# A change to a kernel

A Trainium2 kernel in raw Bass. Each change is traced through the code before it is run; then its result is given, and at the end why.

## The inputs

From the reference program:

~~~python
D_MODEL = 1024
BATCH = 1
SEQ = 1024
DEPTH = 1
DEC_BATCH = 8
DEC_SEQ = 4
PAST_LEN = 2048
PAGE_SIZE = 128
N_META = 16
RET_HEADS = 4
RET_DK = 128
RET_DV = 128
RET_CHUNK = 128
MLA_HEADS = 4
Q_LORA = 384
KV_LORA = 256
QK_NOPE = 128
QK_ROPE = 64
V_DIM = 128
D_FF = 2816
CONV_W = 3
ATTN_BLOCK = 128
ROPE_THETA = 10000.0
EPS = 1e-6
RET_W = RET_HEADS * RET_DV
MLA_W = MLA_HEADS * V_DIM
MIX_W = RET_W + MLA_W
SOFTMAX_SCALE = (QK_NOPE + QK_ROPE) ** -0.5
IN_WIDTHS = (RET_HEADS * RET_DK, RET_HEADS * RET_DK, RET_W, RET_W, Q_LORA, KV_LORA, QK_ROPE)
IN_W = sum(IN_WIDTHS)
IN_SPLITS = tuple(int(s) for s in np.cumsum(IN_WIDTHS)[:-1])
kernel_name = 'hybrid_retention_mla_convffn_step'
_drawn_inputs = setup_inputs
def setup_inputs(seed: int = 0) -> dict:
    key = jax.random.key(seed)
    ks = jax.random.split(key, 24)
    n_pages = PAST_LEN // PAGE_SIZE
    n_used = DEC_BATCH * n_pages
    n_pool = n_used + n_used // 4
    def nrm(k, shape, scale=1.0):
        return jax.random.normal(k, shape, jnp.float32) * scale
    page_table = jax.random.permutation(ks[6], n_pool)[:n_used].reshape(DEC_BATCH, n_pages).astype(jnp.int32)
    return {
        'x_prompt': nrm(ks[0], (BATCH, SEQ, D_MODEL)),
        'x_sample': nrm(ks[1], (DEC_BATCH, DEC_SEQ, D_MODEL)),
        'cache_kv_latent': nrm(ks[2], (DEPTH, n_pool, PAGE_SIZE, KV_LORA)),
        'cache_k_rope': nrm(ks[3], (DEPTH, n_pool, PAGE_SIZE, QK_ROPE)),
        'state_retention': nrm(ks[4], (DEPTH, DEC_BATCH, RET_HEADS, RET_DK, RET_DV), 0.3),
        'state_ffn_conv': nrm(ks[5], (DEPTH, DEC_BATCH, CONV_W - 1, 2 * D_FF)),
        'page_table': page_table,
        'meta_tokens': nrm(ks[7], (N_META, D_MODEL)),
        'g_mix': 1.0 + nrm(ks[8], (DEPTH, D_MODEL), 0.01),
        'w_in': nrm(ks[9], (DEPTH, D_MODEL, IN_W), D_MODEL ** -0.5),
        'g_q': 1.0 + nrm(ks[10], (DEPTH, Q_LORA), 0.01),
        'w_uq': nrm(ks[11], (DEPTH, Q_LORA, MLA_HEADS * (QK_NOPE + QK_ROPE)), Q_LORA ** -0.5),
        'g_kv': 1.0 + nrm(ks[12], (DEPTH, KV_LORA), 0.01),
        'w_uk': nrm(ks[13], (DEPTH, KV_LORA, MLA_HEADS, QK_NOPE), KV_LORA ** -0.5),
        'w_uv': nrm(ks[14], (DEPTH, KV_LORA, MLA_HEADS, V_DIM), KV_LORA ** -0.5),
        'w_out': nrm(ks[15], (DEPTH, MIX_W, D_MODEL), MIX_W ** -0.5),
        'g_ffn': 1.0 + nrm(ks[16], (DEPTH, D_MODEL), 0.01),
        'w_up': nrm(ks[17], (DEPTH, D_MODEL, 2 * D_FF), D_MODEL ** -0.5),
        'conv_w': nrm(ks[18], (DEPTH, CONV_W, 2 * D_FF), CONV_W ** -0.5),
        'conv_b': nrm(ks[19], (DEPTH, 2 * D_FF), 0.01),
        'w_down': nrm(ks[20], (DEPTH, D_FF, D_MODEL), D_FF ** -0.5),
        'g_final': 1.0 + nrm(ks[21], (D_MODEL,), 0.01),
    }
def setup_inputs(seed=0):
    import zlib
    import numpy as np
    out = dict(_drawn_inputs(seed))
    spreads = {}
    factors = {'cache_k_rope': 4.216,
     'g_mix': 3.979,
     'g_q': 8.0,
     'g_kv': 5.921,
     'g_ffn': 5.739,
     'conv_b': 8.0,
     'g_final': 5.492}
    for name, (base, spread) in spreads.items():
        noise = np.random.default_rng([zlib.crc32(name.encode()), seed]).standard_normal(out[name].shape)
        drawn = base * np.exp(spread * noise) if base else spread * noise
        out[name] = __import__('jax').numpy.asarray(drawn.astype(out[name].dtype))
    for name, factor in factors.items():
        out[name] = (out[name] * factor).astype(out[name].dtype)
    return out
~~~

## The kernel

This version passes the check below. Parts that the changes do not touch are left out, as marked.

~~~python
from contextlib import ExitStack, contextmanager
import numpy as np
import concourse.bass as bass
from concourse import mybir
F32 = mybir.dt.float32
F32R = mybir.dt.float32r
I32 = mybir.dt.int32
# ... lines 8 to 13 stand in the diff
DEC_B, DEC_T, META, SEQ = 8, 4, 16, 1024
NS = DEC_B * DEC_T
T0 = NS + META
TOK = T0 + SEQ
PROMPT0 = NS
TP = META + SEQ
NT = 1 + SEQ // P
H, DK = 4, 128
QL, KVL, RO = 384, 256, 64
QK = DK + RO
F = 2816
NF = F // P
PAST, PAGE = 2048, 128
NPAGE = PAST // PAGE
EPS = 1e-6
SCALE = float(QK) ** -0.5
GAMMA = [1.0 - 2.0 ** (-5 - h) for h in range(H)]
SCRATCH = {}
MASKED = -1.0e30
COLS = [(0, 358), (358, 358), (716, 356)]
def col0(j):
    return 0 if j == 0 else T0 + P * (j - 1)
def rows(j):
    return T0 if j == 0 else P
class Kit:
    def __init__(self, nc, whole):
        self.nc = nc
        self.whole = whole
        self.phase_sems = None
    def sb(self, ctx, name, shape, dt=F32):
        return ctx.enter_context(self.nc.sbuf_tensor("s_" + name, list(shape), dt))
    def ps(self, ctx, name, banks):
        return ctx.enter_context(self.nc.psum_tensor("p_" + name, [P, banks, 512], F32))
    def sem(self, name):
        if self.phase_sems is None:
            return self.whole.enter_context(self.nc.semaphore(name))
        handle = self.nc.alloc_semaphore(name=name)
        self.phase_sems.append(handle)
        return handle
    @contextmanager
    def phase(self):
# ... lines 55 to 59 left out
        for n in nums:
            if spans and spans[-1][1] == n:
                spans[-1][1] = n + 1
            else:
                spans.append([n, n + 1])
# ... lines 65 to 71 left out
def split_product(pe, out, hi_w, lo_w, hi_x, lo_x, first, last):
    pe.matmul(out, hi_w, hi_x, start=first, stop=False)
    pe.matmul(out, hi_w, lo_x, start=False, stop=False)
    return pe.matmul(out, lo_w, hi_x, start=False, stop=last)
def store_rows(eng, j, sample_dst, prompt_dst, src, sem):
    n = 0
    if j == 0:
        eng.dma_start(sample_dst[0:NS, :], src[0:NS]).then_inc(sem, 16)
        eng.dma_start(prompt_dst[0:META, :], src[NS:T0]).then_inc(sem, 16)
        n = 2
    else:
        r = META + P * (j - 1)
# ... lines 84 to 86 left out
class NormTurn:
# ... lines 88 to 101 left out
    def bank(self, j, b):
# ... lines 103 to 135 left out
    def hi(self, act, j):
        n, c0 = rows(j), col0(j)
        for b in range(2):
            act.wait_ge(self.turned, 2 * j + b + 1)
            act.activation(self.xh[:, 4 * b:4 * b + 4, c0:c0 + n], self.bank(j, b), ACT.Copy).then_inc(self.hi_out, 1)
    def lo(self, dve, j):
        n, c0 = rows(j), col0(j)
        for b in range(2):
            dve.wait_ge(self.hi_out, 2 * j + b + 1)
            dve.tensor_tensor(self.xl[:, 4 * b:4 * b + 4, c0:c0 + n], self.bank(j, b),
# ... lines 146 to 150 left out
def input_projection(kit, x, t, load_x, ident, xh, xl, gkv_row, gq_row, spill, outs):
    nc = kit.nc
    with ExitStack() as c:
# ... lines 154 to 202 left out
        for i in range(total):
            g, j = divmod(i, NT)
            slot_issued[i % 3] += (5 if j == 0 else 3) if GROUPS[g][0] == "kv" else 1
            issued.append(slot_issued[i % 3])
# ... lines 207 to 215 left out
        with nc.Block() as block:
            @block.sync
            def _(sp):
# ... lines 219 to 230 left out
                for i in range(total):
# ... lines 232 to 242 left out
                    n, c0 = rows(j), col0(j)
# ... lines 244 to 323 left out
            def _(dve):
                def rotate(i, z, heads, d, tab, a, b):
                    n = z.shape[0]
                    half = d // 2
                    cos = tab[0:n, 0, :].unsqueeze(1).to_broadcast([n, heads, d])
                    dve.tensor_tensor(a, z, cos, ALU.mult)
                    for to, of in ((0, half), (half, 0)):
                        sin = tab[0:n, 1, to:to + half].unsqueeze(1).to_broadcast([n, heads, half])
                        m = dve.tensor_tensor(b[:, :, to:to + half], z[:, :, of:of + half], sin, ALU.mult)
# ... lines 333 to 375 left out
            def _(pe):
# ... lines 377 to 379 left out
                for i in range(total):
# ... lines 381 to 389 left out
                    c0 = col0(j)
# ... lines 391 to 398 left out
def retention(kit, t, spill, state_in, state_out_p, state_out_s, ident, mh, ml):
    nc = kit.nc
    NZ = 4
    with ExitStack() as c:
# ... lines 403 to 420 left out
        score_b = kit.ps(c, "rt_score", 1)
# ... lines 422 to 426 left out
        S = {n: kit.sem("rt_" + n) for n in (
            "tables", "old", "eps_set", "turned", "q_out", "k_out", "scored", "kept", "out_done", "state_done",
            "summed", "rooted", "inverted", "scaled", "gated", "back", "hi_out", "lo_out", "state_set",
# ... lines 430 to 434 left out
        with nc.Block() as block:
            @block.sync
            def _(sp):
                def load(j):
                    for i, nm in enumerate(names):
                        sp.dma_start(zt[0:rows(j), j % NZ, i, :], spill[nm][col0(j):col0(j) + rows(j), :]
# ... lines 441 to 470 left out
            def _(act):
# ... lines 472 to 491 left out
                def hi_part(j):
                    n, c0 = rows(j), col0(j)
# ... lines 494 to 505 left out
            def _(dve):
                dve.wait_ge(S["tables"], 32)
                def k_part(j):
                    dve.wait_ge(S["turned"], 2 * j + 2)
                    if j >= 2:
                        dve.wait_ge(S["scored"], j - 1)
                    n = rows(j)
                    dve.tensor_copy(kf[:, j % 2, :, 0:n], heads(turn_b[:, 1, :])[:, :, 0:n]).then_inc(S["k_out"], 1)
                def keep_part(j):
                    n = rows(j)
                    dve.wait_ge(S["scored"], j + 1)
                    if j >= 2:
                        dve.wait_ge(S["out_done"], j - 1)
                    dve.tensor_tensor(pt[0:n, j % 2, :, 0:n], heads(score_b[0:n, 0, :])[:, :, 0:n],
# ... lines 520 to 532 left out
                def gate_part(j):
# ... lines 534 to 539 left out
                    dve.tensor_tensor(og[0:n, j % 2], heads(out_b[0:n, j % 2, :]),
                                      rs[0:n, j, :].unsqueeze(2).to_broadcast([n, H, DK]), ALU.mult
                                      ).then_inc(S["scaled"], 1)
                    dve.wait_ge(S["scaled"], j + 1)
                    dve.tensor_tensor(og[0:n, j % 2], og[0:n, j % 2], heads(zt[0:n, j % NZ, 3, :]), ALU.mult
                                      ).then_inc(S["gated"], 1)
                def lo_part(j):
                    n, c0 = rows(j), col0(j)
# ... lines 548 to 581 left out
            def _(pe):
# ... lines 583 to 603 left out
                for j in range(NT):
# ... lines 605 to 609 left out
                    for h in range(H):
                        m = pe.matmul(score_b[0:n, 0, h * P:h * P + n], kf[:, j % 2, h, 0:n], qf[:, j % 2, h, 0:n],
                                      start=True, stop=True)
                    m.then_inc(S["scored"], 1)
# ... lines 614 to 624 left out
                    if j >= 2:
                        pe.wait_ge(S["scaled"], j - 1)
# ... lines 627 to 629 left out
                    for h in range(H):
                        hd = slice(h * DK, (h + 1) * DK)
                        pe.matmul(out_b[0:n, j % 2, hd], pt[0:n, j % 2, h, 0:n], zt[0:n, j % NZ, 2, hd],
                                  start=True, stop=False, skip_group_check=True)
                        if j:
                            m = pe.matmul(out_b[0:n, j % 2, hd], qf[:, j % 2, h, 0:n], state[:, j % 2, h, :],
                                          start=False, stop=True, skip_group_check=True)
                        else:
                            for b in range(DEC_B):
                                m = pe.matmul(out_b[0:NS, j % 2, hd], q_own[:, h, b, :], s_old[:, b, h, :],
                                              start=False, stop=b == DEC_B - 1, skip_group_check=True)
# ... lines 641 to 653 left out
def latent_projections(kit, t, spill, x, ident, w_uv, w_uk, kn, vt, qn, qp, kp):
    nc = kit.nc
    NZ = 4
    with ExitStack() as c:
# ... lines 658 to 667 left out
        S = {n: kit.sem("lp_" + n) for n in (
            "w_uv", "w_uq", "w_uk", "rope", "turned", "turn_a", "turn_b", "proj", "proj_out", "pe_ready", "rotated", "added",
            "rturned", "r_out")}
        loaded = [kit.sem(f"lp_loaded{i}") for i in range(NZ)]
        items = [("v", j, None) for j in range(NT)]
        items += [("k", h, p) for h in range(H) for p in COLS] + [("q", h, p) for h in range(H) for p in COLS]
        with nc.Block() as block:
            @block.sync
            def _(sp):
                for j in range(NT):
# ... lines 678 to 688 left out
                    r = slice(col0(j), col0(j) + rows(j))
# ... lines 690 to 695 left out
            def _(act):
                def turn_out(j):
                    n, c0 = rows(j), col0(j)
# ... lines 699 to 702 left out
                for i, (kind, a, cols) in enumerate(items):
# ... lines 704 to 709 left out
                    else:
                        to = (kn if kind == "k" else qn)[:, a, cols[0]:cols[0] + cols[1]]
                        act.activation(to, proj_b[:, i % 3, 0:cols[1]], ACT.Copy).then_inc(S["proj_out"], 1)
            @block.vector
            def _(dve):
                def turn_out(j):
                    n, c0 = rows(j), col0(j)
                    dve.wait_ge(S["turned"], 2 * j + 2)
                    dve.tensor_copy(zf[:, 4, c0:c0 + n], turn_b[:, 1, 0:n])
                    dve.tensor_copy(kp[:, c0:c0 + n], turn_b[:, 1, P:P + n]).then_inc(S["turn_b"], 1)
                turn_out(0)
                dve.wait_ge(S["rope"], 16)
                def out_part(j):
                    n, c0 = rows(j), col0(j)
                    dve.wait_ge(S["rturned"], j + 1)
                    dve.tensor_copy(qp[:, :, c0:c0 + n], rturn_b[:, 0, 0:256].rearrange("p (a d) -> p a d", a=2)[:, :, 0:n]
                                    ).then_inc(S["r_out"], 1)
                for j in range(NT):
# ... lines 728 to 732 left out
                    half = RO // 2
# ... lines 734 to 736 left out
                    for to, of in ((0, half), (half, 0)):
                        m = dve.tensor_tensor(t2[0:n, s, :, to:to + half], z[:, :, of:of + half],
                                              rope[0:n, j, 1, to:to + half].unsqueeze(1).to_broadcast([n, H, half]),
# ... lines 740 to 747 left out
            def _(pe):
                def turn(j):
                    n = rows(j)
                    pe.wait_ge(loaded[j % NZ], 48 * (j // NZ + 1))
                    for b, blocks in enumerate(((0, 1, 2, 3), (4, 5))):
                        if j:
                            pe.wait_ge(S["turn_b"] if b else S["turn_a"], j)
                        for i, k in enumerate(blocks):
# ... lines 756 to 758 left out
                def rope_part(j):
                    n, c0 = rows(j), col0(j)
# ... lines 761 to 764 left out
                        m = pe.matmul(rope_b[0:n, j % 2, 0:H * RO], zf[:, k, c0:c0 + n], w_uq[:, k, :, DK:QK],
                                      start=k == 0, stop=k == 2)
                    m.then_inc(S["pe_ready"], 1)
                def rturn_part(j):
                    n = rows(j)
                    pe.wait_ge(S["added"], j + 1)
                    if j:
                        pe.wait_ge(S["r_out"], j)
                    for a in range(2):
                        m = pe.transpose(rturn_b[:, 0, a * P:a * P + n],
                                         t1[0:n, j % 2, 2 * a:2 * a + 2, :].rearrange("p h d -> p (h d)"),
                                         ident[0:n, 0:n])
                    m.then_inc(S["rturned"], 1)
                for i, (kind, a, cols) in enumerate(items):
                    if i + 1 < NT:
                        turn(i + 1)
                    if i < NT:
                        pe.wait_ge(S["turn_a"], i + 1)
                        pe.wait_ge(S["turn_b"], i + 1)
                    if i >= 3:
                        pe.wait_ge(S["proj_out"], i - 2)
                    if kind == "v":
                        n, c0 = rows(a), col0(a)
                        pe.wait_ge(S["w_uv"], 16)
                        for k in range(2):
                            m = pe.matmul(proj_b[0:n, i % 3, :], zf[:, 3 + k, c0:c0 + n],
                                          w_uv[:, k].rearrange("p h n -> p (h n)"), start=k == 0, stop=k == 1)
                    else:
                        pe.wait_ge(S["w_uk"], 16)
                        w, ks = (w_uk, (3, 4)) if kind == "k" else (w_uq, (0, 1, 2))
                        for k, zk in enumerate(ks):
                            m = pe.matmul(proj_b[:, i % 3, 0:cols[1]], w[:, k, a, 0:DK],
                                          zf[:, zk, cols[0]:cols[0] + cols[1]], start=k == 0, stop=k == len(ks) - 1)
                    m.then_inc(S["proj"], 1)
                    if i < NT:
                        rope_part(i)
                    if 1 <= i <= NT:
                        rturn_part(i - 1)
def prompt_attention(kit, t, ident, kn, vt, qn, qp, kp, mh, ml, qn_s, qp_s, pages):
    nc = kit.nc
    items = [(j, h) for j in range(NT) for h in range(H)]
# ... lines 806 to 811 stand in the diff
        sm = kit.sb(c, "pa_sm", [P, len(items), 4])
        score_b = kit.ps(c, "pa_score", 4)
        extra_b = kit.ps(c, "pa_extra", 1)
# ... lines 815 to 821 stand in the diff
            return (NS, META, 1) if j == 0 else (col0(j), P, j + 1)
        turns = []
        for i in range(len(items)):
            nb = geometry(i)[2]
            turns += [(i, b, min(b + 4, nb)) for b in range(0, nb, 4)]
        last_turn = {i: n for n, (i, _, _) in enumerate(turns)}
# ... lines 828 to 847 stand in the diff
            def _(pool):
                pool.memset(pr[:, :, 0:NS], 0.0).then_inc(S["zero"], 1)
                pool.tensor_copy(qn_s[:], qn[:, :, 0:NS])
                pool.tensor_copy(qp_s[:], qp[:, :, 0:NS])
                pool.wait_ge(pages.table, 16)
                for page in range(SEGP):
                    pages.load_pool(pool, 0, page)
            def copy_turn(n, eng):
                i, b0, b1 = turns[n]
                nq = geometry(i)[1]
                eng.wait_ge(S["turned"], n + 1)
                if i >= 2:
                    eng.wait_ge(S["out_done"], i - 1)
                runs = []
                if b0 == 0:
                    runs.append((0, 1, T0))
                    b0 = 1
                if b1 > b0:
                    runs.append((b0, b1, P))
                for x0, x1, nk in runs:
                    off = (x0 % 4) * P
                    src = turn_b[0:nk, n % 2, off:off + (x1 - x0) * P].rearrange("p (b q) -> p b q", q=P)[:, :, 0:nq]
                    dst = pt[0:nk, i % 2, x0:x1, 0:nq]
                    if n % 2 == 0:
                        m = nc.scalar.activation(dst, src, ACT.Copy)
                    else:
                        m = nc.vector.tensor_copy(dst, src)
                m.then_inc(S["act_out"] if n % 2 == 0 else S["dve_out"], 1)
            @block.scalar
            def _(act):
                def exp_part(i):
                    nq = geometry(i)[1]
# ... lines 880 to 887 stand in the diff
                    h, (q0, nq, _) = items[i][1], geometry(i)
                    act.wait_ge(S["out_done"], i + 1)
                    act.activation(mh[:, H + h, q0:q0 + nq], out_b[:, 0, 0:nq], ACT.Copy
                                   ).then_inc(S["hi_out"], 1)
                exp_part(0)
                for i in range(len(items)):
                    if i + 1 < len(items):
                        exp_part(i + 1)
                    for n in range(first_turn[i], last_turn[i] + 1):
                        if n % 2 == 0:
                            copy_turn(n, act)
                    if i:
                        hi_part(i - 1)
                hi_part(len(items) - 1)
            @block.vector
            def _(dve):
                dve.wait_ge(S["causal"], 16)
                dve.wait_ge(S["meta"], H)
                dve.tensor_copy(meta_s[:], extra_b[:, 0, 0:H * META].rearrange("p (h m) -> p h m", h=H)
                                ).then_inc(S["meta_out"], 1)
                dve.wait_ge(S["meta_out"], 1)
                def max_part(i):
                    j, nq = items[i][0], geometry(i)[1]
# ... lines 911 to 921 stand in the diff
                    if len(parts) == 2:
                        most = mx[0:nq, i, 2:3]
                        dve.tensor_tensor(most, mx[0:nq, i, 0:1], mx[0:nq, i, 1:2], ALU.max).then_inc(S["max_b"], 1)
                        dve.wait_ge(S["max_b"], i + 1 - H * (NT - 1))
                    dve.tensor_scalar(mx[0:nq, i, 3:4], most, -SCALE, None, ALU.mult).then_inc(S["max_c"], 1)
                def scale_part(i):
                    j, nq = items[i][0], geometry(i)[1]
                    dve.wait_ge(S["exped"], i + 1)
                    total = sm[0:nq, i, 0:1]
                    if j == NT - 1:
                        total = sm[0:nq, i, 2:3]
                        dve.tensor_tensor(total, sm[0:nq, i, 0:1], sm[0:nq, i, 1:2], ALU.add).then_inc(S["sum_a"], 1)
                        dve.wait_ge(S["sum_a"], i + 1 - H * (NT - 1))
                    dve.reciprocal(sm[0:nq, i, 3:4], total).then_inc(S["sum_b"], 1)
                    dve.wait_ge(S["sum_b"], i + 1)
                    p = pr[0:nq, i % 2, NS:T0 + P * j]
                    dve.tensor_scalar(p, p, sm[0:nq, i, 3:4], None, ALU.mult).then_inc(S["scaled"], 1)
                def lo_part(i):
                    h, (q0, nq, _) = items[i][1], geometry(i)
                    dve.wait_ge(S["hi_out"], i + 1)
                    dve.tensor_tensor(ml[:, H + h, q0:q0 + nq], out_b[:, 0, 0:nq],
                                      mh[:, H + h, q0:q0 + nq].bitcast(F32), ALU.subtract).then_inc(S["lo_out"], 1)
                max_part(0)
                for i in range(len(items)):
                    scale_part(i)
                    if i + 1 < len(items):
                        max_part(i + 1)
                    for n in range(first_turn[i], last_turn[i] + 1):
                        if n % 2:
                            copy_turn(n, dve)
                    if i:
                        lo_part(i - 1)
                lo_part(len(items) - 1)
            @block.tensor
            def _(pe):
                pe.wait_ge(S["zero"], 1)
                def meta_part():
                    q = slice(col0(NT - 1), col0(NT - 1) + P)
                    for h in range(H):
                        half = 64 * (h % 2)
                        out = extra_b[:, 0, h * META:(h + 1) * META]
                        if h:
                            pe.wait_ge(S["meta"], h)
                        pe.matmul(out, qn[:, h, q], kn[:, h, NS:T0], start=True, stop=False, skip_group_check=True)
                        m = pe.matmul(out, qp[half:half + 64, h // 2, q], kp[half:half + 64, NS:T0],
                                      start=False, stop=True, skip_group_check=True)
                        m.then_inc(S["meta"], 1)
                def score_part(i):
                    (j, h), (q0, nq, _) = items[i], geometry(i)
# ... lines 971 to 983 stand in the diff
                    pe.wait_ge(S["scaled"], i + 1)
                    for n in range(first_turn[i], last_turn[i] + 1):
                        _, b0, b1 = turns[n]
                        if n >= 2:
                            turn_out(pe, n - 2)
                        for b in range(b0, b1):
                            k0, nk = (0, T0) if b == 0 else (col0(b), P)
                            m = pe.transpose(turn_b[0:nk, n % 2, (b - b0) * P:(b - b0) * P + nq],
                                             pr[0:nq, i % 2, k0:k0 + nk], ident[0:nq, 0:nq])
                        m.then_inc(S["turned"], 1)
                def value_part(i):
                    h, (_, nq, nb) = items[i][1], geometry(i)
                    for n in range(first_turn[i], last_turn[i] + 1):
                        turn_out(pe, n)
                    if i:
                        pe.wait_ge(S["lo_out"], i)
                    for b in range(nb):
                        nk = T0 if b == 0 else P
                        m = pe.matmul(out_b[:, 0, 0:nq], vt[0:nk, b, h * DK:(h + 1) * DK], pt[0:nk, i % 2, b, 0:nq],
                                      start=b == 0, stop=b == nb - 1, skip_group_check=True)
                    m.then_inc(S["out_done"], 1)
                meta_part()
                score_part(0)
                for i in range(len(items)):
                    if i + 1 < len(items):
                        score_part(i + 1)
                    if i:
                        value_part(i - 1)
                    turn_part(i)
                value_part(len(items) - 1)
GB = 4
QR = 32
SP_B = 2
SEGP = 8
HALVES = NPAGE // SEGP
UP2 = 2
UNITS = SEGP // UP2
SEGS = (DEC_B // GB) * HALVES
SLOT_KV, SLOT_PE = SEGP * GB * KVL, SEGP * GB * RO
SEG_W = SLOT_KV + SLOT_PE
UNIT_W = 2 * (KVL // P + 1) * GB * UP2 * PAGE
class Pages:
    def __init__(self, kit, x, page_sb, slots):
        self.kit, self.x, self.page_sb = kit, x, page_sb
        self.kv = [s[:, 0:SLOT_KV].rearrange("p (g b c) -> p g b c", g=SEGP, b=GB) for s in slots]
        self.pe = [s[:, SLOT_KV:SEG_W].rearrange("p (g b c) -> p g b c", g=SEGP, b=GB) for s in slots]
# ... lines 1030 to 1035 left out
    def load(self, eng, s, p, batches, issuer):
        latents, ropes = self.x["cache_kv_latent"], self.x["cache_k_rope"]
        g, half = divmod(s, HALVES)
        for b in batches:
            at = (GB * g + b) * NPAGE + half * SEGP + p
            page = eng.value_load(self.page_sb[0:1, at:at + 1], min_val=0, max_val=latents.shape[1] - 1)
            for cache, dst in ((latents, self.kv), (ropes, self.pe)):
                eng.dma_start(dst[s % 2][:, p, b, :], cache[0, bass.ds(page, 1)].rearrange("a k c -> (a k) c")
                              ).then_inc(self.unit_in[issuer][s % 2][p // UP2], 16)
    def load_sync(self, sp, s, p):
        self.load(sp, s, p, range(SP_B), "sync")
# ... lines 1047 to 1051 left out
def decode_attention(kit, t, x, spill, ident, pages, keys_turned, w_uk, w_uv, qn_s, qp_s, mh, ml):
    nc = kit.nc
    UC_ = UP2 * PAGE
    with ExitStack() as c:
# ... lines 1056 to 1064 left out
        pr = kit.sb(c, "da_p", [P, SEGP * PAGE + DEC_T])
        pt = kit.sb(c, "da_pt", [P, SEGP + 1, P])
        mx = kit.sb(c, "da_mx", [P, SEGS, 5])
# ... lines 1068 to 1071 left out
        score_b = kit.ps(c, "da_score", 4)
        turn_b = kit.ps(c, "da_turn", 3)
        misc_b = kit.ps(c, "da_misc", 1)
        S = {n: kit.sem("da_" + n) for n in (
            "odd", "own", "own_v", "zero", "wt", "wt_out", "ql", "ql_out", "of", "of_out", "qpe_out",
            "filled", "left_act", "left_dve", "scored", "masked", "max_a", "max_b", "max_c", "max_d", "exped",
            "sum_a", "sum_b", "sum_c", "out_done", "taken", "normed", "oturned", "o_out", "uv", "hi_out", "lo_out")}
        fills = []
        place = {}
        for s in range(SEGS + 1):
            for u in range(UNITS):
# ... lines 1083 to 1085 left out
                if u == 1 and s:
                    place["probs", s - 1] = len(fills)
                    fills += [("probs", s - 1, b) for b in range(0, SEGP, 4)]
                    if (s - 1) % HALVES == HALVES - 1:
                        fills += [("probs", s - 1, SEGP)]
# ... lines 1091 to 1100 left out
        def scores_of(s):
            return score_b[:, 2 * (s % 2):2 * (s % 2) + 2, :].rearrange("p b n -> p (b n)")
        def empty(eng, n, copy):
            kind, s = fills[n][0:2]
            bank = n % 3
            eng.wait_ge(S["filled"], n + 1)
            if kind == "unit":
                _, _, u, cc, b = fills[n]
                q = s * UNITS + u
                if q >= 2:
                    eng.wait_ge(S["scored"], q - 1)
                w = P if cc < 2 else RO
                m = copy(uf[0:w, q % 2, cc, b * UC_:(b + 2) * UC_], turn_b[0:w, bank, :])
            else:
                b = fills[n][2]
                if s:
                    eng.wait_ge(S["out_done"], s * SEGP)
                if b == SEGP:
                    m = copy(pt[0:DEC_T, SEGP, :], turn_b[0:DEC_T, bank, 0:P])
                else:
                    m = copy(pt[:, b:b + 4, :], turn_b[:, bank, :].rearrange("p (b q) -> p b q", b=4))
# ... lines 1122 to 1124 left out
        with nc.Block() as block:
            @block.sync
            def _(sp):
                sp.dma_start(own_t[:], spill["kv"][0:NS, :]).then_inc(S["own"], 16)
                sp.dma_start(own_mask[:], t["own"]).then_inc(S["own"], 16)
# ... lines 1130 to 1134 left out
                for s in range(1, SEGS):
                    for p in range(SEGP):
                        if s >= 2:
                            sp.wait_ge(S["out_done"], (s - 2) * SEGP + p + 1)
                        pages.load_sync(sp, s, p)
                    if has_own(s - 1):
                        sp.wait_ge(S["out_done"], s * SEGP)
                        own_values(s // HALVES)
            @block.gpsimd
            def _(pool):
                pool.memset(qlat[:], 0.0).then_inc(S["zero"], 1)
                pool.memset(qpe[:], 0.0).then_inc(S["zero"], 1)
                pool.wait_ge(S["odd"], 16)
                pool.wait_ge(S["zero"], 2)
# ... lines 1149 to 1153 left out
                for s in range(1, SEGS):
                    for p in range(SEGP):
                        if s >= 2:
                            pool.wait_ge(S["out_done"], (s - 2) * SEGP + p + 1)
                        pages.load_pool(pool, s, p)
            @block.scalar
            def _(act):
# ... lines 1161 to 1166 left out
                def exp_part(s):
# ... lines 1168 to 1170 left out
                    act.activation(pr[:, 0:SEGP * PAGE], scores_of(s), ACT.Exp, bias=mx[:, s, 4:5], scale=SCALE,
                                   accum_out=sm[:, s, 0:1])
                    if has_own(s):
                        act.activation(sm[:, s, 2:3], mx[:, s - 1, 3:4], ACT.Exp, bias=mx[:, s, 4:5], scale=SCALE)
                        act.activation(pr[:, SEGP * PAGE:], misc_b[:, 0, 0:DEC_T], ACT.Exp, bias=mx[:, s, 4:5],
                                       scale=SCALE, accum_out=sm[:, s, 1:2]).then_inc(S["exped"], 1)
                    else:
                        act.activation(sm[:, s, 1:2], mx[:, s, 3:4], ACT.Copy, scale=0.0).then_inc(S["exped"], 1)
# ... lines 1179 to 1200 left out
            def _(dve):
# ... lines 1202 to 1204 left out
                dve.wait_ge(S["zero"], 2)
# ... lines 1206 to 1214 left out
                dve.wait_ge(S["own"], 32)
                def max_part(s):
                    dve.wait_ge(S["scored"], (s + 1) * UNITS)
                    if has_own(s):
                        own = misc_b[:, 0, 0:DEC_T]
                        dve.tensor_tensor(own, own, own_mask[:], ALU.add).then_inc(S["masked"], 1)
                        dve.reduce_max(mx[:, s, 0:1], scores_of(s), AX_X)
                        dve.wait_ge(S["masked"], s // HALVES + 1)
                        dve.reduce_max(mx[:, s, 1:2], own, AX_X).then_inc(S["max_a"], 1)
                        dve.wait_ge(S["max_a"], s // HALVES + 1)
                        dve.tensor_tensor(mx[:, s, 2:3], mx[:, s, 0:1], mx[:, s, 1:2], ALU.max
                                          ).then_inc(S["max_b"], 1)
                        dve.wait_ge(S["max_b"], s // HALVES + 1)
                        dve.tensor_tensor(mx[:, s, 3:4], mx[:, s, 2:3], mx[:, s - 1, 3:4], ALU.max
                                          ).then_inc(S["max_c"], 1)
                    else:
                        dve.reduce_max(mx[:, s, 3:4], scores_of(s), AX_X).then_inc(S["max_c"], 1)
                    dve.wait_ge(S["max_c"], s + 1)
                    dve.tensor_scalar(mx[:, s, 4:5], mx[:, s, 3:4], -SCALE, None, ALU.mult).then_inc(S["max_d"], 1)
                def sum_part(s):
                    g = s // HALVES
                    dve.wait_ge(S["exped"], s + 1)
                    dve.tensor_tensor(sm[:, s, 3:4], sm[:, s, 0:1], sm[:, s, 1:2], ALU.add).then_inc(S["sum_a"], 1)
                    dve.wait_ge(S["sum_a"], g + 1)
                    dve.scalar_tensor_tensor(out=sm[:, s, 4:5], in0=sm[:, s - 1, 0:1], scalar=sm[:, s, 2:3],
                                             in1=sm[:, s, 3:4], op0=ALU.mult, op1=ALU.add).then_inc(S["sum_b"], 1)
                    dve.wait_ge(S["sum_b"], g + 1)
                    dve.reciprocal(sm[:, s, 5:6], sm[:, s, 4:5]).then_inc(S["sum_c"], 1)
                def take_part(s):
                    g = s // HALVES
                    dve.wait_ge(S["out_done"], (s + 1) * SEGP)
# ... lines 1246 to 1291 left out
            def _(pe):
# ... lines 1293 to 1298 left out
                pe.wait_ge(S["own"], 32)
# ... lines 1300 to 1310 left out
                def fill(n):
                    kind, s = fills[n][0:2]
                    bank = n % 3
# ... lines 1314 to 1317 left out
                    if kind == "unit":
                        _, _, u, cc, b = fills[n]
                        src = pages.kv[s % 2] if cc < 2 else pages.pe[s % 2]
                        w = P if cc < 2 else RO
                        c0 = P if cc == 1 else 0
                        for i in range(4):
                            m = pe.transpose(turn_b[0:w, bank, i * P:(i + 1) * P],
                                             src[:, u * UP2 + i % UP2, b + i // UP2, c0:c0 + w], ident[:])
                    else:
                        b = fills[n][2]
                        if b == SEGP:
                            m = pe.transpose(turn_b[0:DEC_T, bank, 0:P], pr[:, SEGP * PAGE:], ident[:])
                        else:
                            for i in range(4):
                                m = pe.transpose(turn_b[:, bank, i * P:(i + 1) * P],
                                                 pr[:, (b + i) * P:(b + i + 1) * P], ident[:])
                    m.then_inc(S["filled"], 1)
                def turn(s, u):
                    pages.wait_unit(pe, s, u)
                    for n in span("unit", s, u):
                        fill(n)
                def scored_cols(out_of, keys_of, g):
                    for cc in range(3):
                        for b in range(GB):
                            w = qlat[:, cc, GB * g + b, :] if cc < 2 else qpe[:, GB * g + b, :]
                            m = pe.matmul(out_of(b), w, keys_of(cc, b), start=cc == 0, stop=cc == 2,
                                          skip_group_check=True, tile_position=(0, QR * b))
                    return m
                def score(s, u):
                    q, g = s * UNITS + u, s // HALVES
                    last = span("unit", s, u)
                    wait_left(pe, last[-1])
                    wait_left(pe, last[-2])
                    if s >= 2 and u == 0:
                        pe.wait_ge(S["exped"], s - 1)
                    m = scored_cols(
                        lambda b: score_b[QR * b:QR * (b + 1), 2 * (s % 2) + u * UC_ // 512,
# ... lines 1355 to 1362 left out
                    m.then_inc(S["scored"], 1)
                def weigh(s):
# ... lines 1365 to 1370 left out
                    if has_own(s):
                        pe.wait_ge(S["own_v"], 16 * (g + 1))
                        for b in range(GB):
                            pe.matmul(misc_b[QR * b:QR * (b + 1), 0, 0:KVL], pt[0:DEC_T, SEGP, QR * b:QR * (b + 1)],
                                      own_b[:, b, :], start=True, stop=False, skip_group_check=True,
                                      tile_position=(0, QR * b))
                    for p in range(SEGP):
                        for b in range(GB):
                            m = pe.matmul(misc_b[QR * b:QR * (b + 1), 0, 0:KVL], pt[:, p, QR * b:QR * (b + 1)],
                                          pages.kv[s % 2][:, p, b, :], start=p == 0 and not has_own(s),
                                          stop=p == SEGP - 1, skip_group_check=True, tile_position=(0, QR * b))
# ... lines 1382 to 1397 left out
                for s in range(SEGS + 1):
                    for u in range(UNITS):
# ... lines 1400 to 1405 left out
                        if u == 1 and s:
                            pe.wait_ge(S["exped"], s)
# ... lines 1408 to 1413 left out
def output_projection(kit, x, xs, xp, mh, ml, h_all, ident, par):
    nc = kit.nc
    with ExitStack() as c:
# ... lines 1417 to 1434 left out
        for i in range(total):
            at[i % 3] += 32 if i % NT == 0 else 16
            need.append(at[i % 3])
# ... lines 1438 to 1443 left out
        with nc.Block() as block:
            @block.sync
            def _(sp):
# ... lines 1447 to 1450 left out
                for i in range(total):
# ... lines 1452 to 1463 left out
                    if j == 0:
                        sp.dma_start(xt[0:NS, i % 3, :], xs[:, cols]).then_inc(loaded[i % 3], 16)
                        sp.dma_start(xt[NS:T0, i % 3, :], x["meta_tokens"][:, cols]).then_inc(loaded[i % 3], 16)
# ... lines 1467 to 1516 left out
            def _(pe):
# ... lines 1518 to 1525 left out
                for i in range(total):
                    g, j = divmod(i, NT)
                    c0 = col0(j)
# ... lines 1529 to 1547 left out
def conv_ffn(kit, x, y, ident, xh, xl, h_all, par, ys, yp):
# ... lines 1549 to 1552 left out
    with ExitStack() as c:
# ... lines 1554 to 1556 left out
        with ExitStack() as c2:
# ... lines 1558 to 1573 left out
            S = {n: kit.sem("ff_" + n) for n in (
                "wa", "wg", "wd", "hi_a", "hi_g", "hi_d", "lo_a", "lo_g", "lo_d", "zero", "up_a", "up_g",
# ... lines 1576 to 1585 left out
            with nc.Block() as block:
                @block.sync
                def _(sp):
# ... lines 1589 to 1614 left out
                    for n, buf in enumerate(state_rows):
# ... lines 1616 to 1623 left out
                def _(pool):
# ... lines 1625 to 1649 left out
                    def pair(n, last):
# ... lines 1651 to 1656 left out
                        for i in range(2):
                            keep(n * 2 + 1, i)
                            if not last:
                                lo_part(n * 2 + 2, i)
                        if not last:
                            params(n * 2 + 2, 0, 0)
                            params(n * 2 + 2, 0, 1)
                    pool.memset(u[:, :, UW:UP], 0.0).then_inc(S["zero"], 1)
                    pool.memset(eps[:], EPS).then_inc(S["zero"], 1)
# ... lines 1666 to 1673 left out
                def _(act):
# ... lines 1675 to 1683 left out
                    def u_part(n, i):
# ... lines 1685 to 1687 left out
                        for q, (c0, w) in enumerate(COLS):
                            act.wait_ge(S["up_" + kd], n * 3 + q + 1)
                            bank = up_b[:, 3 * i + q, 0:w]
                            if q == 0:
                                act.activation(u[:, i, 0:UW].rearrange("p (b r) -> p b r", b=DEC_B)[:, :, 2:],
                                               bank[:, 0:NS].rearrange("p (b r) -> p b r", b=DEC_B), ACT.Copy)
                                mm = act.activation(u[:, i, UP:UP + w - NS], bank[:, NS:], ACT.Copy)
                            else:
                                mm = act.activation(u[:, i, UP + c0 - NS:UP + c0 - NS + w], bank, ACT.Copy)
# ... lines 1697 to 1705 left out
                    def pair(n, last):
# ... lines 1707 to 1712 left out
                        for i in range(2):
                            u_part(n * 2 + 1, i)
                            if not last:
# ... lines 1716 to 1718 left out
                    act.wait_ge(S["zero"], 2)
# ... lines 1720 to 1750 left out
                def _(dve):
# ... lines 1752 to 1766 left out
                    def add_tile(n, q):
                        j, half = divmod(q, 2)
                        r = rows(j)
                        dve.wait_ge(S["down"], n * ND + q + 1)
                        part = h_all[0:r, j, half * 512:(half + 1) * 512]
# ... lines 1772 to 1813 left out
                def _(pe):
                    def up(n, i):
# ... lines 1816 to 1818 left out
                        for q, (c0, w) in enumerate(COLS):
# ... lines 1820 to 1824 left out
                    def down(n):
                        pe.wait_ge(S["lo_d"], n + 1)
                        pe.wait_ge(S["act_lo"], n * 2 + 2)
                        for q in range(ND):
                            j, half = divmod(q, 2)
                            c0, ws = col0(j), slice(half * 512, (half + 1) * 512)
# ... lines 1831 to 1861 left out
def layer(nc, x, t, y):
# ... lines 1863 to 1873 left out
    with ExitStack() as c:
        kit = Kit(nc, c)
# ... lines 1876 to 1879 left out
        def load_x(sp, xt, j, sem):
            if j == 0:
                sp.dma_start(xt[0:NS, 0, :], xs).then_inc(sem, 16)
                sp.dma_start(xt[NS:T0, 0, :], x["meta_tokens"]).then_inc(sem, 16)
# ... lines 1884 to 1887 left out
        with ExitStack() as c1:
# ... lines 1889 to 1895 left out
            with ExitStack() as c2:
# ... lines 1897 to 1905 left out
                qp = view(2 * TOK).rearrange("p (a t) -> p a t", a=2)
                kp = view(TOK)
                with kit.phase():
                    latent_projections(kit, t, spill, x, ident, w_uv, w_uk, kn, vt, qn, qp, kp)
                page_sb = kit.sb(c2, "page_table", [1, DEC_B * NPAGE], I32)
                seg0 = kit.sb(c2, "pages0", [P, SEG_W])
                pages = Pages(kit, x, page_sb, [seg0, wide[:, 0:SEG_W]])
                with kit.phase():
                    prompt_attention(kit, t, ident, kn, vt, qn, qp, kp, mh, ml, qn_s, qp_s, pages)
                with kit.phase():
                    decode_attention(kit, t, x, spill, ident, pages, wide[:, SEG_W:SEG_W + UNIT_W], w_uk, w_uv,
# ... lines 1917 to 1924 left out
def tables():
# ... lines 1926 to 1932 left out
    for i in range(META):
        pos[0, NS + i], step[0, NS + i], left[0, NS + i] = i, i, META - 1 - i
    for j in range(1, NT):
        pos[j] = META + P * (j - 1) + np.arange(P)
    step[1], left[1] = np.arange(P), P - 1 - np.arange(P)
    def rope(d):
# ... lines 1939 to 1941 left out
        both = np.stack([np.concatenate([cos, cos], -1), np.concatenate([-sin, sin], -1)], 2)
        return np.ascontiguousarray(both.transpose(1, 0, 2, 3)).astype(np.float32)
    g = np.array(GAMMA)
    decay = np.zeros((P, 2, 2, H))
    for kind in range(2):
        n = T0 if kind == 0 else P
# ... lines 1948 to 1953 left out
    chunk[:NS], chunk[NS:T0] = np.arange(NS) // DEC_T, DEC_B
    for h in range(H):
        keep[:, h, :] = np.where(l >= m, g[h] ** -float(P), 0.0)
        same = (chunk[:, None] == chunk[None, :]) & (chunk[:, None] >= 0) & (l >= m)
        length = np.where(chunk[:, None] == DEC_B, META, DEC_T)
        keep0[:, h, :] = np.where(same, g[h] ** -length.astype(float), 0.0)
    causal = np.where(m >= l, 0.0, MASKED)
    own = np.zeros((P, DEC_T))
    own[:] = 0.0
    for r in range(P):
        i = r % DEC_T
        own[r] = np.where(np.arange(DEC_T) <= i, 0.0, MASKED)
    batch_of = (np.arange(NS)[:, None] // DEC_T == np.arange(DEC_B)[None, :]).astype(np.float32)
    out = {"ident": np.eye(P), "rope_ret": rope(DK), "rope_pe": rope(RO), "decay": decay,
           "keep": np.stack([keep0, keep], 1), "causal": causal, "own": own, "batch_of": batch_of}
    return {n: np.ascontiguousarray(v, dtype=np.float32) for n, v in out.items()}
# ... lines 1970 to 1977 left out
def kernel(**inputs):
# ... lines 1979 to 1982 left out
    arrays.update({"t_" + n: v for n, v in tables().items()})
    aps = {n: nc.dram_tensor("in_" + n, a.shape, mybir.dt.from_np(a.dtype), kind="ExternalInput").ap()
           for n, a in arrays.items()}
    outs = {n: nc.dram_tensor("out_" + n, s, F32, kind="ExternalOutput").ap() for n, s in _OUTS}
    layer(nc, {n: a for n, a in aps.items() if n[:2] != "t_"}, {n[2:]: a for n, a in aps.items() if n[:2] == "t_"}, outs)
    r = _run(nc, [{"in_" + n: a for n, a in arrays.items()}], core_ids=[0])
    return tuple(r.results[0]["out_" + n] for n, _ in _OUTS)
~~~

## The check

Each version is built for the chip and then run in the instruction-level simulator with its race detector on. The run must end, and the outputs must be finite and agree with the reference within bounds. A version can fail by a data race, a semaphore race, a deadlock, NaN or inf, wrong values, a read of memory that it has not written, or a refusal by the build. The simulator fills memory that was never written with NaN and refuses most reads of bytes that still belong to an earlier tile.

## Change 1, to the kernel above

~~~diff
--- before.py
+++ after.py
@@ -8,6 +8,7 @@
 ALU = mybir.AluOpType
 ACT = mybir.ActivationFunctionType
 AX_X = mybir.AxisListType.X
+AX_XY = mybir.AxisListType.XY
 P = 128
 D = 1024
 KD = D // P
@@ -806,6 +807,7 @@
     with ExitStack() as c:
         causal = kit.sb(c, "pa_causal", [P, P])
         meta_s = kit.sb(c, "pa_meta", [P, H, META])
+        q_sw = kit.sb(c, "pa_q_sw", [P, 2, 2, P])
         pr = kit.sb(c, "pa_p", [P, 2, T0 + SEQ])
         pt = kit.sb(c, "pa_pt", [P, 2, NT, P])
         mx = kit.sb(c, "pa_mx", [P, len(items), 4])
@@ -815,7 +817,7 @@
         out_b = kit.ps(c, "pa_out", 1)
         turn_b = kit.ps(c, "pa_turn", 2)
         S = {n: kit.sem("pa_" + n) for n in (
-            "causal", "zero", "meta", "meta_out", "scored", "masked", "max_a", "max_b", "max_c", "exped", "sum_a", "sum_b", "scaled",
+            "causal", "zero", "swapped", "meta", "meta_out", "scored", "masked", "max_a", "max_b", "max_c", "exped", "sum_a", "sum_b", "scaled",
             "turned", "act_out", "dve_out", "out_done", "hi_out", "lo_out")}
         def geometry(i):
             j, h = items[i]
@@ -828,20 +830,39 @@
         first_turn = {i: n for n, (i, _, _) in reversed(list(enumerate(turns)))}
         def turn_out(eng, n):
             eng.wait_ge(S["act_out"] if n % 2 == 0 else S["dve_out"], n // 2 + 1)
+        def pieces(i):
+            j, nq = items[i][0], geometry(i)[1]
+            bank = [score_b[0:nq, 2 * (i % 2) + b, :] for b in range(2)]
+            if j < 2:
+                return [(bank[0][:, 0:META + P * j], NS, META + P * j)]
+            k0, n = (T0, P * j) if j == NT - 1 else (NS, META + P * j)
+            return [(bank[b][:, 0:n // 2], k0 + b * (n // 2), n // 2) for b in range(2)]
         def scores(i):
-            j, nq = items[i][0], geometry(i)[1]
-            two = score_b[0:nq, 2 * (i % 2):2 * (i % 2) + 2, :].rearrange("p b n -> p (b n)")
-            if j < NT - 1:
-                return [(two[:, 0:META + P * j], NS, META + P * j)]
-            return [(two[:, 0:P * j], T0, P * j), (meta_s[0:nq, items[i][1], :], NS, META)]
+            (j, h), nq = items[i], geometry(i)[1]
+            parts = pieces(i)
+            k0, n = parts[0][1], sum(p[2] for p in parts)
+            to = pr[0:nq, i % 2, k0:k0 + n]
+            if len(parts) == 1:
+                return [(parts[0][0], to)]
+            both = score_b[0:nq, 2 * (i % 2):2 * (i % 2) + 2, 0:n // 2]
+            out = [(both, to.rearrange("p (b n) -> p b n", b=2))]
+            if j == NT - 1:
+                out.append((meta_s[0:nq, h, :], pr[0:nq, i % 2, NS:T0]))
+            return out
         with nc.Block() as block:
             @block.sync
             def _(sp):
                 sp.dma_start(causal[:], t["causal"]).then_inc(S["causal"], 16)
                 pages.load_table(sp)
                 sp.wait_ge(pages.table, 16)
-                for page in range(SEGP):
-                    pages.load_sync(sp, 0, page)
+                for j in range(2, NT):
+                    if j >= 4:
+                        sp.wait_ge(S["scored"], H * (j - 1))
+                    for a in (0, 64):
+                        sp.dma_start(q_sw[64 - a:128 - a, j % 2], qp[a:a + 64, :, col0(j):col0(j) + P]
+                                     ).then_inc(S["swapped"], 16)
+                    pages.load_sync(sp, 0, j - 2)
+                pages.load_sync(sp, 0, SEGP - 1)
                 for u in range(UNITS):
                     pages.wait_unit(sp, 0, u)
             @block.gpsimd
@@ -880,8 +901,8 @@
                     act.wait_ge(S["max_c"], i + 1)
                     if i >= 2:
                         act.wait_ge(S["turned"], last_turn[i - 2] + 1)
-                    for n, (region, k0, nk) in enumerate(scores(i)):
-                        m = act.activation(pr[0:nq, i % 2, k0:k0 + nk], region, ACT.Exp,
+                    for n, (region, to) in enumerate(scores(i)):
+                        m = act.activation(to, region, ACT.Exp,
                                            bias=mx[0:nq, i, 3:4], scale=SCALE, accum_out=sm[0:nq, i, n:n + 1])
                     m.then_inc(S["exped"], 1)
                 def hi_part(i):
@@ -911,11 +932,12 @@
                     dve.wait_ge(S["scored"], i + 1)
                     parts = scores(i)
                     w = META if j == 0 else P
-                    own = parts[0][0][:, parts[0][2] - w:]
+                    last = pieces(i)[-1]
+                    own = last[0][:, last[2] - w:]
                     dve.tensor_tensor(own, own, causal[0:nq, 0:w], ALU.add).then_inc(S["masked"], 1)
                     dve.wait_ge(S["masked"], i + 1)
-                    for n, (region, _, _) in enumerate(parts):
-                        m = dve.reduce_max(mx[0:nq, i, n:n + 1], region, AX_X)
+                    for n, (region, _) in enumerate(parts):
+                        m = dve.reduce_max(mx[0:nq, i, n:n + 1], region, AX_X if len(region.shape) == 2 else AX_XY)
                     m.then_inc(S["max_a"], 1)
                     dve.wait_ge(S["max_a"], i + 1)
                     most = mx[0:nq, i, 0:1]
@@ -971,13 +993,19 @@
                     half = 64 * (h % 2)
                     if i >= 2:
                         pe.wait_ge(S["exped"], i - 1)
-                    region, k0, n = scores(i)[0]
-                    pieces = [(region[:, a:min(a + 512, n)], k0 + a, min(512, n - a)) for a in range(0, n, 512)]
-                    for out, k0, nk in pieces:
+                    if h == 0 and j >= 2:
+                        pe.wait_ge(S["swapped"], 32 * (j - 1))
+                    parts = pieces(i)
+                    for out, k0, nk in parts:
                         pe.matmul(out, qn[:, h, q0:q0 + nq], kn[:, h, k0:k0 + nk], start=True, stop=False,
                                   skip_group_check=True)
-                        m = pe.matmul(out, qp[half:half + 64, h // 2, q0:q0 + nq], kp[half:half + 64, k0:k0 + nk],
-                                      start=False, stop=True, skip_group_check=True)
+                    for b, (out, k0, nk) in enumerate(parts):
+                        w = qp[half:half + 64, h // 2, q0:q0 + nq]
+                        if b:
+                            half = 64 - half
+                            w = q_sw[half:half + 64, j % 2, h // 2, :]
+                        m = pe.matmul(out, w, kp[half:half + 64, k0:k0 + nk], start=False, stop=True,
+                                      skip_group_check=True)
                     m.then_inc(S["scored"], 1)
                 def turn_part(i):
                     nq = geometry(i)[1]
~~~

### Trace

1. The hunks, in order.
 - `AX_XY` is added as a constant.
 - `q_sw`, SBUF [128, 2, 2, 128] fp32, is added: 2048 bytes per partition.
 - The semaphore `swapped` is added.
 - `pieces(i)` is new and `scores(i)` is rewritten. They cover `score_b` banks 2*(i%2) and 2*(i%2)+1, and views of `pr`.
 - The sync queue issues two DMAs from `qp` to `q_sw` for each j in 2..8, interleaved with the seg 0 page loads, with a wait on `scored` from j = 4.
 - `exp_part` writes the `to` view.
 - `max_part` takes `own` from the last piece and reduces over XY for 3-D regions.
 - `score_part` waits on `swapped`, issues all `qn` products first, then the rope products, with the second piece using `q_sw` on the other row half.

2. Shapes of the pieces. NT = 9, so j runs 0..8.
 - j = 0: 16 columns. j = 1: 144, one piece at NS.
 - j = 2: n = 272, halves of 136. j = 5: n = 656, halves of 328. j = 7: n = 912, halves of 456.
 - j = 8: `(T0, P * j)` gives 1024, halves of 512, exactly one 2 KiB bank each.
 Every n is even, so no column is lost. Does the causal block fit in the last piece? `last[2] - w` is 8 at j = 2 and 384 at j = 8, never negative, and the last piece ends at the tile's own 128 keys. It fits.

3. Views in `scores`. `both` is [nq, 2, n/2] with a bank step of 512, and `to` is the contiguous `pr` range split as (b n). Column b*(n/2)+c of `to` is key k0 + b*(n/2) + c, matching `k0 + b * (n // 2)` in `pieces`. For j = 8 the second part is `meta_s` into `pr[..., NS:T0]`, the same range as `NS, META` before. The softmax accumulator sums over both banks into `sm[.., 0:1]`, and `reduce_max` over XY gives one [nq, 1] value. `pr` columns NS..T0+P*j are all written before `scale_part` reads them. Partitions come from dim 0 alone, as the Trainium skill's SBUF page asks. No fault.

4. PE groups. Order for two pieces: qn into bank A (start), qn into bank B (start), rope into A, rope into B. Could a `start` clear the other group? The Trainium skill's PSUM page limits a `first_mm` clear to the bank written, and A and B are different banks, so each rope product adds to its own bank. Do the two rope products collide as different row tiles? One uses partitions `half`, the other `64 - half`, but they write different banks, and that page's prohibition concerns one bank. The final increment sits on the rope product into B. TensorE matmuls complete in program order, so A is done too. Closed.

5. Operands of the swapped product. `q_sw[64 - a:128 - a, j % 2]` takes `qp[a:a + 64, :, ...]`. With a = 0, rows 64..127 get the even heads; with a = 64, rows 0..63 get the odd heads. For h = 1, half = 64; piece 1 sets half = 0 and reads `q_sw[0:64, j % 2, 0, :]`, the right query. `kp[0:64]` must hold the same rope key as `kp[64:128]`. `kp` is written on all 128 partitions by `dve.tensor_copy(kp[:, c0:c0 + n], turn_b[:, 1, P:P + n])`, and odd heads already read the upper half while even heads read the lower, so both hold the key. Weights and keys start on the same partition.

6. Reuse of the `q_sw` slots. j = 4 rewrites slot 0 after `scored` >= 12. Items 8..11 are j = 2, and the twelfth increment is item 11, so the readers have finished. j = 8 waits for 28, which covers j = 6. Can the sync queue lock up? `scored` 12 needs `swapped` for j = 2 only, issued earlier. Page loads 0..6 go with j = 2..8, and page 7 follows the loop, so all eight pages are loaded. No cycle is visible.

7. The count on `swapped`. Each j adds 2 * 16 = 32. PE waits `32 * (j - 1)`: 32 at j = 2, 64 at j = 3, 96 at j = 4, 224 at j = 8; the totals agree with 7 * 32. But which DMAs can supply the first 32? The wait on the sync queue is guarded by `if j >= 4`, so j = 2 issues two DMAs, loads a page, and j = 3 issues two more without any wait for the first pair. Four DMAs on one semaphore can be in flight. `load_sync` reads a page number and issues its copies; its printed lines hold no wait on `swapped`.

8. Does queue order save it? The Trainium skill's DMA page says completion is not FIFO per issuing engine, and that two DMAs in flight sharing one semaphore can let a wait pass before the earlier one has landed; it advises one semaphore per in-flight slot. So value 32 can be made of increments from j = 2 and j = 3 together, while part of `q_sw[:, 0]` is not yet written. PE's `wait_ge(S["swapped"], 32)` can therefore be met by different increments.

9. A middle trip. j = 4 is issued once `scored` reaches 12, that is, with PE entering j = 3. PE's wait for 64 at item 12 is then unordered with the j = 4 increments, which may stand in for missing j = 3 ones. Last trips: j = 8 issues at `scored` 28, while PE waits for 192 at j = 7; the same overlap. Only the final wait, 224, is met by one unique set. The double buffering protects the bytes against overwriting but does not separate the increments; `loaded[j % NZ]` elsewhere uses one semaphore per slot.

10. Remaining places. ScalarE and VectorE keep their chains on `max_c`, `masked` and `max_a`. Bank reuse still waits `exped` >= i - 1, which covers both banks of item i - 2. The full SBUF sum cannot be formed from the printed lines; growth is 2 KiB.

11. Weighing. The arithmetic, banks and layouts hold. The fault is `swapped`: the `wait_ge` of 32 at j = 2 may be met by the j = 3 pair, on a program structure that is always present. It should be reported as a semaphore race; the unordered read of `q_sw` would be its data-race side. The forecast is a failure by semaphore race.

Verdict before the run: it fails with a semaphore race (chance of passing: 8 in 100).

### Result

The version failed with a semaphore race.

~~~text
SemaphoreRace: PE (I-5558) waits for semaphore $199 pa_swapped >= 32, which can be met by SP (I-3986) (incremented it to 16), SP (I-3987) (incremented it to 32) and also by SP (I-4026) (incremented it to 48), SP (I-4027) (incremented it to 64): on hardware the wait may pass after either.
~~~

## Trying a fix

Steps 7 and 8 found it: `pa_swapped` ($199) >= 32 at j = 2 counts SP I-3986 and I-3987, while the j = 3 pair, I-4026 and I-4027, may stand in. One semaphore per slot separates them and also mends step 9's later waits.

~~~diff
--- before.py
+++ after.py
@@ -818,5 +818,5 @@
         turn_b = kit.ps(c, "pa_turn", 2)
         S = {n: kit.sem("pa_" + n) for n in (
-            "causal", "zero", "swapped", "meta", "meta_out", "scored", "masked", "max_a", "max_b", "max_c", "exped", "sum_a", "sum_b", "scaled",
+            "causal", "zero", "swapped0", "swapped1", "meta", "meta_out", "scored", "masked", "max_a", "max_b", "max_c", "exped", "sum_a", "sum_b", "scaled",
             "turned", "act_out", "dve_out", "out_done", "hi_out", "lo_out")}
         def geometry(i):
@@ -861,5 +861,5 @@
                     for a in (0, 64):
                         sp.dma_start(q_sw[64 - a:128 - a, j % 2], qp[a:a + 64, :, col0(j):col0(j) + P]
-                                     ).then_inc(S["swapped"], 16)
+                                     ).then_inc(S[f"swapped{j % 2}"], 16)
                     pages.load_sync(sp, 0, j - 2)
                 pages.load_sync(sp, 0, SEGP - 1)
@@ -995,5 +995,5 @@
                         pe.wait_ge(S["exped"], i - 1)
                     if h == 0 and j >= 2:
-                        pe.wait_ge(S["swapped"], 32 * (j - 1))
+                        pe.wait_ge(S[f"swapped{j % 2}"], 32 * (j // 2))
                     parts = pieces(i)
                     for out, k0, nk in parts:
~~~

Slot 0 counts 32, 64, 96, 128 at j = 2, 4, 6, 8 and slot 1 counts 32, 64, 96 at j = 3, 5, 7, which is `32 * (j // 2)`. The pair for j is issued after `scored` reaches `H * (j - 1)`, so after PE's wait for j - 2 on the same semaphore. The new costs are one more semaphore and a possible second fault that the race hid, in values or elsewhere; both look unlikely. Chance of passing: 88 in 100.

The patched version passed the check.

The run confirms that one semaphore per slot clears the race and that the outputs stay within bounds; the patched version was not run on a chip. The patch cures the fault. It adds no wait and gives up no overlap, only one more semaphore. The forecast's "The pair for j is issued after `scored`" holds from j = 4, by `if j >= 4`; j = 2 and 3 are each the first on their semaphore.

## Why change 1 failed

For a wait for at least a count of DMA increments, an increment that the wait did not count is safe only when it is ordered after the wait or after the increments that the wait counted. The sync queue's order gives neither, since a DMA's increments come with its completion. Before the change there was nothing to count: the rope products read `qp` itself, written in the phase before.

A chip could be harmed too: the Trainium skill's DMA page says two DMAs in flight on one semaphore can let a wait pass before the earlier has landed, and saw stale reads on trn2. Stale `q_sw` reads here: not run.

The trace in hindsight. Steps 7 and 8 decided it. Step 9 holds too: the j = 5 pair is issued at `scored` 16, which item 15 brings, so at the wait for 64 only the j = 4 pair may be early; and 224 is the full total of 7 * 32, so the last wait needs every increment. The patched version's pass bears out steps 3 to 6 for the simulator only, and that it was built answers the space sum in step 10. Step 7 rested on the printed `load` body, not a guess.

To carry over. When a change adds DMAs into a double buffer, look at each DMA that a wait does not count but that increments the same semaphore. It must be issued after the consumer has passed that wait, or after the DMAs that the wait counts have completed. One semaphore per slot gives this where, as here, a slot's next DMA is already held until the consumer has passed its wait for the previous one.
